# A change to a kernel

A Trainium2 kernel in Tile. Each change is traced through the code before it is run; then its result is given, and at the end why.

## The inputs

From the reference program:

~~~python
D_MODEL = 1024
BATCH = 1
SEQ = 512
DEPTH = 2
DEC_BATCH = 1
DEC_SEQ = 64
PAST_LEN = 512
CHUNK = 64
Q_BLOCK = 128
EPS = 1e-6
N_BRANCH = 3
D_CONV = 512
CONV_W = 3
FOX_HEADS = 8
FOX_HD = 64
FOX_W = FOX_HEADS * FOX_HD
MLA_HEADS = 8
QK_NOPE = 64
QK_ROPE = 32
V_HD = 64
Q_LORA = 384
KV_LORA = 256
MLA_W = MLA_HEADS * V_HD
ROPE_THETA = 10000.0
N_MEM = 256
CA_HEADS = 4
CA_HD = 128
CA_W = CA_HEADS * CA_HD
D_FF = 2816
FFN_CONV_W = 3
IN_SPLITS = (D_CONV, D_CONV, D_CONV, FOX_W, FOX_W, FOX_W, FOX_HEADS, Q_LORA, KV_LORA, QK_ROPE, D_MODEL, D_MODEL, D_MODEL)
D_IN = 3 * D_CONV + 3 * FOX_W + FOX_HEADS + Q_LORA + KV_LORA + QK_ROPE + N_BRANCH * D_MODEL
kernel_name = 'hybrid_streaming_encoder_step'
~~~

The reference program's inputs, by name, type and shape:

~~~text
x_prompt: float32 [1, 512, 1024]
x_sample: float32 [1, 64, 1024]
cache_fox_k: float32 [2, 1, 512, 8, 64]
cache_fox_v: float32 [2, 1, 512, 8, 64]
cache_fox_logf: float32 [2, 1, 512, 8]
cache_mla_ckv: float32 [2, 1, 512, 256]
cache_mla_kr: float32 [2, 1, 512, 32]
state_conv: float32 [2, 1, 2, 512]
state_ffn_conv: float32 [2, 1, 2, 5632]
cache_mem_k: float32 [2, 1, 256, 4, 128]
cache_mem_v: float32 [2, 1, 256, 4, 128]
mem_prompt: float32 [1, 256, 1024]
w_in: float32 [2, 1024, 6824]
b_forget: float32 [2, 8]
conv_w: float32 [2, 3, 512]
g_q_lora: float32 [2, 384]
g_kv_lora: float32 [2, 256]
w_uq: float32 [2, 384, 8, 96]
w_uk: float32 [2, 256, 8, 64]
w_uv: float32 [2, 256, 8, 64]
w_conv_out: float32 [2, 512, 1024]
w_fox_out: float32 [2, 512, 1024]
w_mla_out: float32 [2, 512, 1024]
w_mix_out: float32 [2, 1024, 1024]
g_mem: float32 [2, 1024]
w_ca_q: float32 [2, 1024, 4, 128]
w_ca_k: float32 [2, 1024, 4, 128]
w_ca_v: float32 [2, 1024, 4, 128]
w_ca_o: float32 [2, 4, 128, 1024]
w_up: float32 [2, 1024, 5632]
ffn_conv_w: float32 [2, 3, 5632]
w_down: float32 [2, 2816, 1024]
g_norms: float32 [2, 6, 1024]
~~~

## The kernel

This version passes the check below. Parts that the changes do not touch are left out, as marked.

~~~python
from contextlib import ExitStack
import numpy as np
import concourse.bass as bass
import concourse.tile as tile
from concourse import mybir
from concourse._compat import with_exitstack
F32 = mybir.dt.float32
F32R = mybir.dt.float32r
BF16 = mybir.dt.bfloat16
AF = mybir.ActivationFunctionType
ALU = mybir.AluOpType
AX = mybir.AxisListType
PSUM = bass.MemoryType.PSUM
DRAM = bass.MemoryType.DRAM
P = 128
NP_, NS = 512, 64
NT = NP_ + NS
HALF = ((0, 288), (288, 576))
EPS = 1e-6
DM = 1024
DFF = 2816
NMEM = 256
MLA_SCALE = (64 + 32) ** -0.5
CA_SCALE = 128 ** -0.5
# ... lines 25 to 30 stand in the diff
G_N, G_Q, G_KV, G_MEM, CW, BF, SC, FW, SF = 0, 48, 51, 53, 61, 73, 74, 90, 222
NPAR = 398
FQ, FK, CQ, CKV, CX, CC, CB, GATE, MIX, CAQ, UP, MK, NW8 = 0, 4, 8, 11, 13, 17, 21, 25, 49, 57, 61, 105, 109
class Weights:
    def __init__(self, pieces):
        self.pieces = pieces
    def cols(self, c, n):
        hi, lo = self.pieces[c // 512]
        o = c % 512
        return hi[:, o:o + n], lo[:, o:o + n]
class Kernel:
    def __init__(self, ctx, tc, I, O, L):
        self.tc, self.nc, self.I, self.O, self.L = tc, tc.nc, I, O, L
        nc = self.nc
        e = ctx.enter_context
        self.const = e(tc.tile_pool(name="const", bufs=1))
        self.raw = e(tc.tile_pool(name="raw", bufs=3))
        self.wp = e(tc.tile_pool(name="wp", bufs=10))
        self.hp = e(tc.tile_pool(name="hp", bufs=16))
        self.xp = e(tc.tile_pool(name="xp", bufs=8))
        self.rp = e(tc.tile_pool(name="rp", bufs=1))
        self.sm = e(tc.tile_pool(name="sm", bufs=4))
        self.dram = e(tc.tile_pool(name="scr", bufs=1, space=DRAM))
        self.psum = e(tc.tile_pool(name="psum", bufs=1, space=PSUM))
        self.dtags, self.dcount = DENSE, 0
        c = self.const
        self.ident = c.tile([P, 128], F32, name="ident")
        nc.sync.dma_start(self.ident, I["cst"][:, 0:128])
        self.cos = c.tile([P, NT], F32, name="cos")
        self.sin = c.tile([P, NT], F32, name="sin")
        self.ones = c.tile([P, 128], F32, name="ones")
        nc.vector.memset(self.ones, 1.0)
        self.negh = c.tile([P, 4], F32, name="negh")
        nc.vector.memset(self.negh, -0.5)
        self.identb = c.tile([P, 128], BF16, name="identb")
        nc.vector.tensor_copy(self.identb, self.ident)
        self.masks = c.tile([P, 320], BF16, name="masks")
        mraw = self.raw.tile([P, 1024], F32, tag="raw", name="mraw")
        nc.sync.dma_start(mraw[:, 0:585], I["cst"][:, 128:713])
        nc.vector.tensor_copy(self.masks, mraw[:, 0:320])
        self.bsel = c.tile([P, 259], F32R, name="bsel")
        nc.vector.tensor_copy(self.bsel, mraw[:, 320:579])
        self.bcol = c.tile([P, 6], F32, name="bcol")
        nc.vector.tensor_copy(self.bcol, mraw[:, 579:585])
        self.causal = self.masks[:, 0:128]
        self.chunk = self.masks[:, 128:256]
        self.causal2 = self.masks[:, 256:320]
        self.x_scr = self.dram.tile([8, P, NT], F32, name="x_scr")
# ... lines 79 to 84 stand in the diff
    def bank(self, tag, shape=(P, 512)):
        return self.psum.tile(list(shape), F32, tag=tag, name="ps_" + tag, bufs={"d": 2, "S": 2, "T": 2, "o": 1, "n": 1}[tag])
    def dbank(self):
        self.dcount += 1
        return self.bank(self.dtags[self.dcount % len(self.dtags)])
    def act(self, out, in_, scale=1.0, func=AF.Copy, **k):
        self.nc.scalar.activation(out, in_, func, scale=scale, **k)
    def sub(self, out, a, b):
        self.nc.vector.tensor_tensor(out, a, b, op=ALU.subtract)
    def split(self, hi, lo, src):
        self.act(hi, src)
        self.sub(lo, src, hi.bitcast(F32))
    def split_scaled(self, hi, lo, src, scale):
        self.act(hi, src, scale=scale)
        self.nc.vector.scalar_tensor_tensor(lo, src, scale, hi.bitcast(F32), op0=ALU.mult, op1=ALU.subtract)
    def load_w(self, ap, cols):
        pieces = []
        for c0 in range(0, cols, 1024):
            n0 = min(1024, cols - c0)
            raw = self.raw.tile([P, 1024], F32, tag="raw", name="raw")
            self.nc.sync.dma_start(raw[:, :n0], ap[:, c0:c0 + n0])
            for c in range(0, n0, 512):
                n = min(512, n0 - c)
                hi = self.wp.tile([P, 512], F32R, tag="wh", name="wh")
                lo = self.wp.tile([P, 512], F32R, tag="wl", name="wl")
                self.split(hi[:, :n], lo[:, :n], raw[:, c:c + n])
                pieces.append((hi, lo))
        return Weights(pieces)
    def mm3(self, ps, w, x, first, last):
        mm = self.nc.tensor.matmul
        mm(ps, w[0], x[0], start=first, stop=False)
        mm(ps, w[0], x[1], start=False, stop=False)
        mm(ps, w[1], x[0], start=False, stop=last)
    def dense_half(self, W, c0, M, acts, a, b):
        ps = self.dbank()
        out = ps[:M, :b - a]
        KT = len(acts)
        for kt in range(KT):
            hi, lo = acts[kt]
            K = hi.shape[0]
            wh, wl = W.cols(c0 + kt * M, M)
            self.mm3(out, (wh[:K], wl[:K]), (hi[:, a:b], lo[:, a:b]), kt == 0, kt == KT - 1)
        return out
    def tok_major(self, acts, t0, n, W, c0, N):
        ps = self.dbank()
        out = ps[:n, :N]
        KT = len(acts)
        for kt in range(KT):
            hi, lo = acts[kt]
            self.mm3(out, (hi[:, t0:t0 + n], lo[:, t0:t0 + n]), W.cols(c0 + kt * N, N), kt == 0, kt == KT - 1)
# ... lines 135 to 139 left out
    def rstd(self, acc, n, dim, pool):
        nc = self.nc
        c = 96 if n % 96 == 0 else 128
        ns = n // c
        ps = self.bank("n", [P, 512])
        for j in range(ns):
            nc.tensor.matmul(ps[:c, j:j + 1], acc[:, j * c:(j + 1) * c], self.ones[:, 0:1], start=True, stop=True)
        s = self.sm.tile([P, 4], F32, tag="s", name="s")
        nc.vector.tensor_scalar(s[:c, :ns], ps[:c, :ns], 1.0 / dim, EPS, op0=ALU.mult, op1=ALU.add)
        r = self.sm.tile([P, 4], F32, tag="r", name="r")
        nc.gpsimd.tensor_tensor(r[:c, :ns], s[:c, :ns], self.negh[:c, :ns], op=ALU.pow)
        d = pool.tile([P, 288], F32, tag="nd", name="nd", bufs=1)
        nc.vector.tensor_tensor(
            d[:c, :n].rearrange("p (j c) -> p j c", c=c),
            self.ident[:c, None, :c].to_broadcast([c, ns, c]),
            r[:c, :ns, None].to_broadcast([c, ns, c]),
            op=ALU.mult,
        )
        R = self.bank("n", [P, 512])
        nc.tensor.matmul(R[:, :n], self.ones[:c, :], d[:c, :n], start=True, stop=True)
        return R[:, :n]
    def sumsq_add(self, acc, ap, first, n, pool, eng=None):
        if first:
            self.act(acc, ap, func=AF.Square)
        else:
            q = pool.tile([P, 288], F32, tag="sq", name="sq", bufs=self.nsq)
            self.act(q[:, :n], ap, func=AF.Square)
            (eng or self.nc.vector).tensor_tensor(acc, acc, q[:, :n], op=ALU.add)
    def sums(self, pool, tag, n=2, bufs=4):
        return [pool.tile([P, 288], F32, tag=tag, name=tag, bufs=bufs) for _ in range(n)]
    def square(self, out, ap):
        self.act(out, ap, func=AF.Square)
    def square_pool(self, out, ap):
        self.nc.gpsimd.tensor_tensor(out, ap, ap, op=ALU.mult)
    def sumsq8(self, accs, ap, kt, pool, np_, square=None):
        square = square or self.square
        on_pool = kt in np_
        k = int(on_pool)
        if kt == 7:
            q = pool.tile([P, 288], F32, tag="sq", name="sq", bufs=self.nsq)
            square(q, ap)
            accs.append(q)
        elif kt == (np_[0] if on_pool else min(set(range(8)) - set(np_))):
            square(accs[k], ap)
        else:
            q = pool.tile([P, 288], F32, tag="sq", name="sq", bufs=self.nsq)
            square(q, ap)
# ... lines 187 to 190 left out
    def mean_eps(self, acc):
        nc = self.nc
        ps = self.bank("T")
        for j in range(3):
            for i, t in enumerate(acc):
                nc.tensor.matmul(ps[:96, j:j + 1], t[:, j * 96:(j + 1) * 96], self.ones[:, 0:1],
                                 start=(i == 0), stop=(i == len(acc) - 1))
        s = self.sm.tile([P, 4], F32, tag="s", name="s")
        nc.vector.tensor_scalar(s[:96, 0:3], ps[:96, 0:3], 1.0 / DM, EPS, op0=ALU.mult, op1=ALU.add)
        return s
    def spread(self, r, tag, pool):
        d = pool.tile([P, 288], F32, tag="nd", name="nd", bufs=1)
        self.nc.vector.tensor_tensor(
            d[:96].rearrange("p (j c) -> p j c", c=96),
            self.ident[:96, None, :96].to_broadcast([96, 3, 96]),
            r[:96, 0:3, None].to_broadcast([96, 3, 96]),
            op=ALU.mult,
        )
        R = self.bank(tag)[:, :288]
        self.nc.tensor.matmul(R, self.ones[:96, :], d[:96], start=True, stop=True)
        return R
    def rpow(self, s):
        r = self.sm.tile([P, 4], F32, tag="r", name="r")
        self.nc.gpsimd.tensor_tensor(r[:96, 0:3], s[:96, 0:3], self.negh[:96, 0:3], op=ALU.pow)
        return r
    def apply_h(self, xs, kt, hf, g0, h):
        a, b = HALF[hf]
        g = (self.prm2 or self.prm)[:, g0 + kt:g0 + kt + 1]
        x, (hi, lo) = xs[kt][:, a:b], h[kt]
        self.act(hi[:, a:b], x, scale=g)
        self.nc.vector.scalar_tensor_tensor(lo[:, a:b], x, g, hi[:, a:b].bitcast(F32), op0=ALU.mult, op1=ALU.subtract)
    def set_rstd(self, s, hf, pool):
        a, b = HALF[hf]
        if hf == 0:
            self.rn = self.rp.tile([P, NT], F32, tag="rn", name="rn")
# ... lines 226 to 232 stand in the diff
    def tok_rstd(self, r, n):
        nc = self.nc
        out = self.sm.tile([P, 8], F32, tag="rt", name="rt", bufs=2)
        ps = self.bank("T")
        for tt in range((n + 127) // 128):
            k = min(128, n - tt * 128)
            nc.tensor.matmul(ps[:k, tt:tt + 1], r[0:1, tt * 128:tt * 128 + k], self.ones[0:1, 0:1], start=True, stop=True)
        full = n // 128
        for a in range(0, full, 2):
            nc.vector.tensor_copy(out[:, a:a + 2], ps[:, a:a + 2])
        if n % 128:
            nc.vector.tensor_copy(out[:n % 128, full:full + 1], ps[:n % 128, full:full + 1])
        return out
    def scaled(self, out, ps, a, b):
        self.nc.vector.tensor_tensor(out, ps, self.rn[:ps.shape[0], a:b], op=ALU.mult)
    def boundary(self, xs, m, acc, hf, g1, g2, h, pool):
        nc = self.nc
        a, b = HALF[hf]
        R = self.spread(self.rpow(self.mean_eps(acc)), "n", pool)
        for kt in range(8):
            t = pool.tile([P, 288], F32, tag="nt", name="nt", bufs=3)
            nc.vector.scalar_tensor_tensor(t, m[kt][:, a:b], self.par(g1 + kt), R, op0=ALU.mult, op1=ALU.mult)
            (nc.gpsimd if kt in APOOL else nc.vector).tensor_tensor(xs[kt][:, a:b], xs[kt][:, a:b], t, op=ALU.add)
            if h is not None:
                self.apply_h(xs, kt, hf, g2, h)
        if h is not None:
            self.x_rstd(xs, hf, pool)
    def out_proj(self, load, body, evac, m, finish, pool, skew=SKEW):
        nc = self.nc
        accs = [self.sums(pool, "pacc") for _ in range(2)]
        ws = {}
# ... lines 264 to 269 left out
            self.sumsq8(accs[hf], evac(m2, ps), t, pool, OPOOL)
        for t in range(8 - skew):
            do(t, 0)
            do(t, 1)
        for t in range(8 - skew, 8):
            do(t, 0)
        finish(0, accs[0])
        for t in range(8 - skew, 8):
            do(t, 1)
        finish(1, accs[1])
    def evac_copy(self, m2, ps):
        self.act(m2, ps)
        return m2
    def skewed(self, n, load, do):
        ws = {}
        g = min(SKEW, n)
        for hf in range(2):
            for t in range(g):
                if t not in ws:
                    ws[t] = load(t)
                do(t, hf, ws[t])
        for t in range(g, n):
            w = load(t)
            do(t, 0, w)
            do(t, 1, w)
    def memory_norm(self, mt, pool):
        acc = pool.tile([P, 288], F32, tag="acc", name="acc", bufs=2)
        for kt in range(8):
            if kt == 0:
                self.nc.gpsimd.tensor_tensor(acc[:, :NMEM], mt[:, 0], mt[:, 0], op=ALU.mult)
                continue
# ... lines 301 to 333 stand in the diff
        nc.sync.dma_start(cr, I["ckv_c"][l])
        ck = []
        for kt in range(2):
            hi = pool.tile([P, 512], F32R, tag="ch", name="ch", bufs=2)
            lo = pool.tile([P, 512], F32R, tag="cl", name="cl", bufs=2)
            self.split(hi, lo, cr[:, kt])
            ck.append((hi, lo))
        W = self.load_w(I["ukv"][l, 0], 1024)
        for pr in range(4):
            ps = self.dense_half(W, pr * 256, 128, ck, 0, 512)
            k = pool.tile([P, 2, 512], F32R, tag="k", name="k", bufs=2)
            self.split(k[:, 0], k[:, 1], ps)
            nc.sync.dma_start(self.kc_scr[l][pr].rearrange("k p n -> p k n"), k.bitcast(F32))
        W = self.load_w(I["ukv"][l, 1], 1024)
        for v in range(2):
            vt = pool.tile([P, 2, 4, 256], F32R, tag="vt", name="vt", bufs=2)
            for kt in range(4):
                ps = self.tok_major(ck, kt * 128, 128, W, v * 512, 256)
                self.split_v(vt[:, :, kt].rearrange("p q (s d) -> p q s d", d=64), ps)
            nc.sync.dma_start(self.vc_scr[l][2 * v:2 * v + 2].rearrange("q p k d -> p q k d"), vt.bitcast(F32))
    def split_v(self, vt, src):
        s = src.rearrange("p (q h d) -> p q h d", h=2, d=64)
        n = src.shape[0]
        self.act(vt[:n, :, 0:4:3, :], s)
        self.sub(vt[:n, :, 1:3, :], s, vt[:n, :, 0:4:3, :].bitcast(F32))
    def softmax_rows(self, S, p, nm, sums, i, n):
        nc = self.nc
        nc.vector.tensor_reduce(nm[:, i:i + 1], S, axis=AX.X, op=ALU.max, negate=True)
        nc.scalar.activation(p, S, AF.Exp, bias=nm[:, i:i + 1], scale=1.0, accum_out=sums[:, i:i + 1])
    def attn_head(self, scores, mask, v, par, of, pool):
        nc = self.nc
        mm = nc.tensor.matmul
        nm = self.sm.tile([P, 4], F32, tag="nm", name="nm")
        sums = self.sm.tile([P, 4], F32, tag="sums", name="sums")
        rec = self.sm.tile([P, 4], F32, tag="rec", name="rec")
        ps = []
        for i in range(4):
# ... lines 371 to 375 left out
            self.softmax_rows(S[:, :n], p[:, :n], nm, sums, i, n)
            ps.append(p)
        nc.vector.reciprocal(rec, sums)
        for i in range(4):
            n = 128 * (i + 1)
            nc.vector.tensor_scalar(ps[i][:, :n], ps[i][:, :n], rec[:, i:i + 1], None, op0=ALU.mult)
# ... lines 382 to 405 left out
    def attn_sample(self, scores, mask, vc, vn, of, pool):
# ... lines 407 to 409 left out
        sums = self.sm.tile([P, 4], F32, tag="sums", name="sums")
# ... lines 411 to 413 left out
        for hf, (a, b) in enumerate(HALF):
# ... lines 415 to 419 left out
            Ss.append(S)
        nc.vector.tensor_tensor(nm[:, 2:3], nm[:, 0:1], nm[:, 1:2], op=ALU.min)
        for hf, (a, b) in enumerate(HALF):
            nc.scalar.activation(p[:, a:b], Ss[hf][:, :288], AF.Exp, bias=nm[:, 2:3], scale=1.0,
                                 accum_out=sums[:, hf:hf + 1])
        nc.vector.tensor_tensor(sums[:, 2:3], sums[:, 0:1], sums[:, 1:2], op=ALU.add)
        nc.vector.reciprocal(rec[:, 0:1], sums[:, 2:3])
        nc.vector.tensor_scalar(p, p, rec[:, 0:1], None, op0=ALU.mult)
# ... lines 428 to 432 left out
        hi = pool.tile([P, 512], F32R, tag="pth", name="pth", bufs=self.npt)
        lo = pool.tile([P, 512], F32R, tag="ptl", name="ptl", bufs=self.npt)
# ... lines 435 to 455 left out
    def forget_bias(self, l, z, pool):
        nc, I, O = self.nc, self.I, self.O
# ... lines 458 to 462 left out
        stt(a[r], z[r], -1.0, z[r], op0=ALU.mult, op1=ALU.max)
        e = t("lf_e")
        self.act(e[r], a[r], scale=-1.0, func=AF.Exp)
# ... lines 466 to 470 left out
        nc.vector.tensor_scalar(e[r], e[r], -0.5, 1.0, op0=ALU.mult, op1=ALU.add)
        nc.vector.tensor_tensor(u[r], u[r], e[r], op=ALU.mult)
# ... lines 473 to 475 left out
        nc.gpsimd.dma_start(O["lf"][l], lf[r])
# ... lines 477 to 482 left out
        for src, n in ((lf, 512), (lc, NT)):
            cum = t("cum")
            nc.vector.tensor_tensor_scan(cum[r, :n], zero[r, :n], src[r, :n], 0.0, op0=ALU.add, op1=ALU.add)
# ... lines 486 to 488 left out
            parts.append((n, ch, cl))
# ... lines 490 to 492 left out
    def bias_rows(self, n, ch, cl, g, pool):
# ... lines 494 to 505 left out
        if n == 512:
            self.act(br, place(0, 0, 512), func=AF.Identity, scale=-1.0, bias=col(1))
            self.act(bl, place(2, 0, 512), func=AF.Identity, bias=col(0))
        else:
            for a, b in HALF:
                self.act(br[:, a:b], place(0, a, b), func=AF.Identity, scale=-1.0, bias=col(1))
            ps = place(2, 512, 576)
            for k in range(2):
                self.act(bl[:, 64 * k:64 * k + 64], ps, func=AF.Identity, scale=col(2 + k), bias=col(4 + k))
        return bl, br
    def token_values(self, acts, W, c0, pool, out=None, rt=None):
        vts = []
        for tt in range(5):
            n = 128 if tt < 4 else 64
            ps = self.tok_major(acts, tt * 128, n, W, c0, 256)
            vt = pool.tile([P, 2, 4, 64], F32R, tag="v" if tt < 4 else "v4", name="vt", bufs=5 if tt < 4 else 1)
            if out is not None:
                f = pool.tile([P, 256], F32, tag="vf", name="vf", bufs=2)
                self.act(f[:n], ps, scale=rt[:n, tt:tt + 1])
                ps = f[:n]
                self.nc.gpsimd.dma_start(out[tt * 128:tt * 128 + n], f[:n])
            self.split_v(vt, ps)
            vts.append(vt)
        return vts
    def zero_q(self):
        self.qbd = []
        for i in range(2):
# ... lines 533 to 535 left out
            self.qbd.append(ts)
    def q_blockdiag(self, pr, src, scale):
        hi, lo = self.qbd[pr % 2]
        for s in (slice(0, 64), slice(64, 128)):
            self.split_scaled(hi[s, s], lo[s, s], src[s], scale)
        return hi, lo
    def fox_bias(self, l, h, pool, W=None):
        nc, I = self.nc, self.I
# ... lines 544 to 546 left out
        for a, b in HALF:
            ps = self.dense_half(W, 0, 40, h, a, b)
            self.scaled(krf[0:32, a:b], ps[0:32], a, b)
            nc.vector.tensor_tensor(z[32:40, a:b], ps[32:40], self.rn[32:40, a:b], op=ALU.mult)
# ... lines 551 to 553 left out
        nc.gpsimd.dma_start(self.O["kr"][l], krf[0:32])
        nc.gpsimd.dma_start(self.kr_scr[l], krf[0:32])
        return bias
    def fox(self, l, h, bias, ob):
        nc, tc, I, O = self.nc, self.tc, self.I, self.O
        mm = nc.tensor.matmul
        with tc.tile_pool(name=f"fox{l}", bufs=1, reuse_waits="tile") as pool:
            rt = self.tok_rstd(self.rn, NT)
            for pr in range(4):
                if pr % 2 == 0:
                    W = self.load_w(I["wv"][l, pr // 2], 2048)
                    v = self.token_values(h, W, 0, pool, out=O["fv"][l, pr // 2], rt=rt)
# ... lines 566 to 576 left out
                self.split_scaled(qh, ql, qf[:, 0:512], 0.125)
# ... lines 578 to 585 left out
                nc.gpsimd.dma_start(O["fk"][l, pr], kf)
# ... lines 587 to 599 left out
                for q in range(2):
                    hd = 2 * pr + q
                    rr = slice(64 * q, 64 * q + 64)
                    bl, br = bias[0][hd // 4]
                    b0 = 32 * (hd % 4)
# ... lines 605 to 625 left out
    def rope(self, out, src, n):
        nc = self.nc
        sh = self.xp.tile([P, NT], F32, tag="x", name="rs")
        nc.vector.stream_shuffle(sh[:n], src[:n], list(range(16, 32)) + list(range(16)))
        nc.vector.tensor_tensor(sh[:n], sh[:n], self.sin[:n], op=ALU.mult)
        nc.gpsimd.tensor_tensor(out[:n], src[:n], self.cos[:n], op=ALU.mult)
        nc.vector.tensor_tensor(out[:n], out[:n], sh[:n], op=ALU.add)
    def mla(self, l, h, oc):
        nc, tc, I, O = self.nc, self.tc, self.I, self.O
        mm = nc.tensor.matmul
        with tc.tile_pool(name=f"lat{l}", bufs=1, reuse_waits="tile") as lp:
            with tc.tile_pool(name=f"latt{l}", bufs=1, reuse_waits="tile") as pool:
                cq, ckv, krp, krs = self.latents(l, h, lp, pool)
            self.conv(l, h, self.o_scr[l][0], CONV_AT[-1])
            with tc.tile_pool(name=f"mla{l}", bufs=1, reuse_waits="tile") as pool:
                self.mla_heads(l, h, cq, ckv, krp, krs, oc, pool)
    def latents(self, l, h, lp, pool):
        nc, I, O = self.nc, self.I, self.O
        if True:
            def latent(t0, n, g0, dim, tag, out=None):
                f = [pool.tile([P, NT], F32, tag=tag + "f", name="latf", bufs=n) for i in range(n)]
                accs = [pool.tile([P, 288], F32, tag="acc", name="acc", bufs=2) for _ in range(2)]
# ... lines 648 to 655 left out
                for hf, (a, b) in enumerate(HALF):
                    R = self.rstd(accs[hf], b - a, dim, pool)
                    for i in range(n):
                        nc.vector.scalar_tensor_tensor(f[i][:, a:b], f[i][:, a:b], self.par(g0 + i), R, op0=ALU.mult, op1=ALU.mult)
# ... lines 660 to 666 left out
            ckv = latent(CKV, 2, G_KV, 256, "ckvn", out=O["ckv"][l])
# ... lines 668 to 673 left out
            for dst, src in ((krp[:, 0:512], krr[:, 0:512]), (krs[:, 0:512], cr), (krs[:, 512:], krr[:, 512:])):
                self.act(dst[0:32], src)
                self.act(dst[32:64], src)
                self.sub(dst[64:96], src, dst[0:32].bitcast(F32))
            return cq, ckv, krp, krs
    def mla_heads(self, l, h, cq, ckv, krp, krs, oc, pool):
        nc, I, O = self.nc, self.I, self.O
        mm = nc.tensor.matmul
        if True:
            Wk = self.load_w(I["ukv"][l, 0], 1024)
            Wv = self.load_w(I["ukv"][l, 1], 1024)
            for g in range(2):
# ... lines 686 to 688 left out
                for a, b in HALF:
                    ps = self.dense_half(W, 0, 128, cq, a, b)
                    self.act(qf[:, a:b], ps, scale=MLA_SCALE)
# ... lines 692 to 698 left out
                for pq in range(2):
                    pr = 2 * g + pq
                    qr = pool.tile([96, 2 * NT], F32R, tag="qr", name="qr", bufs=1)
                    for k, src in enumerate((rh, rl, rh)):
                        r = slice(32 * k, 32 * k + 32)
                        sa = src[64 * pq:64 * pq + 32].bitcast(F32)
                        sb = src[64 * pq + 32:64 * pq + 64].bitcast(F32)
# ... lines 706 to 718 left out
                    for a, b in HALF:
                        e = min(b, 512)
                        ps = self.dense_half(Wq, 0 if pq == 0 else 384, 128, cq, a, b)
                        self.split_scaled(qh[:, a:e], ql[:, a:e], ps[:, :e - a], MLA_SCALE)
# ... lines 723 to 747 left out
                           start=False, stop=last)
                    self.attn_sample(sscores, None, lambda j: vs[:, j], v[4][:64, pq].rearrange("p s d -> p (s d)"), of, pool)
                    nc.sync.dma_start(oc[pr], of)
                    if pr in CONV_AT:
                        self.conv(l, h, self.o_scr[l][0], CONV_AT[pr])
    def conv_taps(self, y, u, w0, ntap):
        stt = self.nc.vector.scalar_tensor_tensor
        self.act(y, u[:, 2:580], scale=self.par(w0 + 2 * ntap))
        stt(y, u[:, 1:579], self.par(w0 + ntap), y, op0=ALU.mult, op1=ALU.add)
        stt(y, u[:, 0:578], self.par(w0), y, op0=ALU.mult, op1=ALU.add)
    def pads(self, u, col):
        self.nc.gpsimd.tensor_copy(u[:, 0:2], self.par(col, 2))
        self.nc.gpsimd.tensor_copy(u[:, 514:516], self.par(col + 2, 2))
    def state(self, dst, u):
        self.nc.gpsimd.tensor_copy(dst[:, 0:2], u[:, 512:514])
        self.nc.gpsimd.tensor_copy(dst[:, 2:4], u[:, 578:580])
    def begin(self, h, bpool):
        nc, tc, I = self.nc, self.tc, self.I
        with tc.tile_pool(name="n0", bufs=1, reuse_waits="tile") as pool:
            mt = pool.tile([P, 8, NMEM], F32, name="mt")
            with tc.tile_pool(name="lat", bufs=1, reuse_waits="tile") as lp:
                self.cached_latents(0, lp)
                W = self.load_w(I["krff"][0], 320)
                xs = []
                for kt in range(8):
                    xs.append(self.xp.tile([P, NT], F32, tag="x", name="x"))
                    nc.sync.dma_start(xs[kt], I["xT"][kt])
                nc.sync.dma_start(mt, I["memT"])
                nc.sync.dma_start(self.cos, I["cst"][:, 713:1289])
                nc.sync.dma_start(self.sin, I["cst"][:, 1289:1865])
                for hf in range(2):
                    for kt in range(8):
# ... lines 780 to 790 stand in the diff
        with self.tc.tile_pool(name=f"fb{l}", bufs=1, reuse_waits="tile") as pool:
            bias = self.fox_bias(l, h, pool) if l else self.begin(h, pool)
            self.fox(l, h, bias, self.o_scr[l][1])
        self.mla(l, h, self.o_scr[l][2])
    def conv(self, l, h, scr, js):
        nc, O = self.nc, self.O
        for j in js:
            if j == 0:
                self.cst = self.sm.tile([P, 4, 4], F32, tag="cst", name="cst", bufs=1)
                self.rsq = self.xp.tile([P, NT], F32, tag="x", name="rsq")
                nc.vector.tensor_tensor(self.rsq, self.rn, self.rn, op=ALU.mult)
            st = self.cst
            cc = self.xp.tile([P, NT], F32, tag="x", name="cc")
            cb = self.xp.tile([P, NT], F32, tag="x", name="cb")
            u = self.xp.tile([P, 580], F32, tag="x", name="u")
            y = self.xp.tile([P, 580], F32, tag="x", name="y")
            self.pads(u, SC + 4 * j)
            W = self.w8(l, CC + j)
            for a, b in HALF:
                nc.vector.tensor_tensor(cc[:, a:b], self.dense_half(W, 0, 128, h, a, b), self.rsq[:, a:b], op=ALU.mult)
            W = self.w8(l, CX + j)
            for a, b in HALF:
                ps = self.dense_half(W, 0, 128, h, a, b)
                e = min(b, 512)
                nc.vector.tensor_tensor(u[:, a + 2:e + 2], ps[:, :e - a], cc[:, a:e], op=ALU.mult)
                if b > 512:
                    nc.vector.tensor_tensor(u[:, 516:580], ps[:, 512 - a:], cc[:, 512:], op=ALU.mult)
            W = self.w8(l, CB + j)
            for a, b in HALF:
                self.scaled(cb[:, a:b], self.dense_half(W, 0, 128, h, a, b), a, b)
            self.conv_taps(y[:, 0:578], u, CW + j, 4)
            self.state(st[:, j], u)
            nc.vector.tensor_tensor(cb[:, 0:512], cb[:, 0:512], y[:, 0:512], op=ALU.mult)
            nc.vector.tensor_tensor(cb[:, 512:], cb[:, 512:], y[:, 514:578], op=ALU.mult)
            nc.sync.dma_start(scr[j], cb)
            if j == 3:
                nc.gpsimd.dma_start(O["conv"][l], st)
    def merge(self, l, h, pool):
        nc, I, O = self.nc, self.I, self.O
# ... lines 830 to 839 left out
        mf = [pool.tile([P, NT], F32, tag="mf", name="mf", bufs=8) for _ in range(8)]
# ... lines 841 to 843 left out
        for br in range(3):
            src = []
            for j in range(4):
                f = self.xp.tile([P, NT], F32, tag="x", name="of")
                nc.sync.dma_start(f, self.o_scr[l][br][j])
                c = pair("mhl" if br == 1 else "cp")
                self.split(c[0], c[1], f)
                src.append(c)
            for j in range(8):
# ... lines 853 to 856 left out
                for a, b in HALF:
                    ps = self.dense_half(Wy, (j % 2) * 512, 128, src, a, b)
                    if br == 0:
                        nc.vector.tensor_tensor(mf[j][:, a:b], ps, sg[:, a:b], op=ALU.mult)
                    else:
                        nc.vector.tensor_tensor(tm[:, a:b], ps, sg[:, a:b], op=ALU.mult)
                        nc.gpsimd.tensor_tensor(mf[j][:, a:b], mf[j][:, a:b], tm[:, a:b], op=ALU.add)
                if br == 2:
                    c = (pool.tile([P, NT], F32R, tag="mhl", name="mh", bufs=16),
                         pool.tile([P, NT], F32R, tag="mhl", name="ml", bufs=16))
                    for a, b in HALF:
                        self.split(c[0][:, a:b], c[1][:, a:b], mf[j][:, a:b])
                    mhl.append(c)
        return mhl
    def cross(self, l, h, oh, pool):
        nc, I = self.nc, self.I
# ... lines 873 to 875 left out
        def qdo(t, hf, W):
            a, b = HALF[hf]
            ps = self.dense_half(W, 0, 128, h, a, b)
            f = pool.tile([P, 288], F32, tag="nt", name="nt", bufs=3)
            self.scaled(f, ps, a, b)
            self.split_scaled(qs[t][0][:, a:b], qs[t][1][:, a:b], f, CA_SCALE)
        self.skewed(4, lambda t: self.w8(l, CAQ + t), qdo)
        def mem(k_ap, v_ap):
            out = []
            for tag, ap in (("mk", k_ap), ("mv", v_ap)):
# ... lines 886 to 890 left out
                out.append((hi, lo))
            return out
        for pr in range(2):
            mk, mv = mem(self.mk_scr[l][2 * pr:2 * pr + 2].rearrange("h p m -> p h m"),
                         self.mv_scr[l][:, :, 256 * pr:256 * pr + 256].rearrange("t p d -> p t d"))
            for q in range(2):
                hd = 2 * pr + q
                qh, ql = qs[hd]
                nm = self.sm.tile([P, 4], F32, tag="nm", name="nm")
                sums = self.sm.tile([P, 4], F32, tag="sums", name="sums")
                rec = self.sm.tile([P, 4], F32, tag="rec", name="rec")
                ps = []
                for i2 in range(2):
                    S = self.bank("S", [P, 2, 256])
                    p = pool.tile([P, 2, 256], F32, tag="p", name="p", bufs=4)
                    for k in range(2):
                        c = slice(128 * (2 * i2 + k), 128 * (2 * i2 + k) + 128)
                        self.mm3(S[:, k], (qh[:, c], ql[:, c]), (mk[0][:, q], mk[1][:, q]), True, True)
                    nc.vector.tensor_reduce(nm[:, 2 * i2:2 * i2 + 2], S, axis=AX.X, op=ALU.max, negate=True)
                    for k in range(2):
                        i = 2 * i2 + k
                        nc.scalar.activation(p[:, k], S[:, k], AF.Exp, bias=nm[:, i:i + 1], scale=1.0,
                                             accum_out=sums[:, i:i + 1])
                    ps.append(p)
                nc.vector.reciprocal(rec, sums)
                for i in range(4):
                    nc.vector.tensor_scalar(ps[i // 2][:, i % 2], ps[i // 2][:, i % 2], rec[:, i:i + 1], None, op0=ALU.mult)
                pts = []
                for j in range(2):
# ... lines 920 to 925 left out
                    pts.append((hi, lo))
                o = self.bank("o", [P, 512])
                d = slice(128 * q, 128 * q + 128)
                for j in range(2):
                    self.mm3(o, (mv[0][:, j, d], mv[1][:, j, d]), pts[j], j == 0, j == 1)
                self.split(oh[hd][0][:, 0:512], oh[hd][1][:, 0:512], o)
            mk, mv = mem(I["mem_kc"][l, pr], I["mem_vc"][l, pr])
            nm = self.sm.tile([P, 4], F32, tag="nm", name="nm")
            sums = self.sm.tile([P, 4], F32, tag="sums", name="sums")
# ... lines 935 to 937 left out
            for q in range(2):
                qh, ql = qs[2 * pr + q]
                self.mm3(S[:64, q], (qh[:, 512:], ql[:, 512:]), (mk[0][:, q], mk[1][:, q]), True, True)
            nc.vector.tensor_reduce(nm[:64, 0:2], S[:64], axis=AX.X, op=ALU.max, negate=True)
            for q in range(2):
                nc.scalar.activation(p[:64, q], S[:64, q], AF.Exp, bias=nm[:64, q:q + 1], scale=1.0,
                                     accum_out=sums[:64, q:q + 1])
            nc.vector.reciprocal(rec[:64, 0:2], sums[:64, 0:2])
            for q in range(2):
                nc.vector.tensor_scalar(p[:64, q], p[:64, q], rec[:64, q:q + 1], None, op0=ALU.mult)
# ... lines 948 to 956 left out
            for j in range(2):
                c = slice(128 * j, 128 * j + 128)
                self.mm3(o[:, :256], (hi[:, c], lo[:, c]), (mv[0][:, j], mv[1][:, j]), j == 0, j == 1)
# ... lines 960 to 966 left out
    def ffn(self, l, h, m, xs, finish, pool):
        nc, I, O = self.nc, self.I, self.O
# ... lines 969 to 980 left out
        def done(j, us):
            ys = []
            for k in range(2):
# ... lines 984 to 987 left out
                ys.append(y)
            self.act(ys[0][:, 0:578], ys[0][:, 0:578], func=AF.Gelu_apprx_tanh)
            t = pool.tile([P, NT], F32, tag="at", name="at", bufs=1)
            nc.vector.tensor_tensor(t[:, 0:512], ys[0][:, 0:512], ys[1][:, 0:512], op=ALU.mult)
            nc.vector.tensor_tensor(t[:, 512:], ys[0][:, 514:578], ys[1][:, 514:578], op=ALU.mult)
# ... lines 993 to 1007 left out
        def down(j0, j1):
# ... lines 1009 to 1012 left out
            if j1 == 22:
                nc.gpsimd.dma_start(O["ffn"][l], st)
# ... lines 1015 to 1030 left out
            for j, (us, W) in enumerate(pre):
                emit(j, hf, W, us)
        for j, (us, W) in enumerate(pre):
            done(j, us)
        todo = list(STAGES)
        for j in range(g, 22):
            pair(j)
            if todo and j == todo[0][1]:
                down(*todo.pop(0))
        down(*todo.pop(0))
    def run(self):
        nc, tc, I, O = self.nc, self.tc, self.I, self.O
        self.prms, self.prm2 = [], None
        for l in range(self.L):
            t = self.const.tile([P, FW], F32, name=f"prm{l}")
            nc.sync.dma_start(t, I["par"][l, :, :FW])
            self.prms.append(t)
        self.npt, self.nsq = 2, 2
        self.zero_q()
        self.prm = self.prms[0]
        h = self.new_h()
        for l in range(self.L):
            self.mixers(l, h)
            with tc.tile_pool(name=f"mix{l}", bufs=1, reuse_waits="tile") as pool:
                mhl = self.merge(l, h, pool)
                m = [pool.tile([P, NT], F32, tag="mf", name="m", bufs=8) for _ in range(8)]
                xs = []
                for kt in range(8):
                    t = self.xp.tile([P, NT], F32, tag="x", name="x")
                    nc.sync.dma_start(t, (I["xT"] if l == 0 else self.x_scr)[kt])
                    xs.append(t)
                h = self.new_h()
# ... lines 1063 to 1068 stand in the diff
                self.cross(l, h, oh, pool)
                m = [pool.tile([P, NT], F32, tag="cq", name="m", bufs=8) for _ in range(8)]
                h = self.new_h()
                wy = {}
                def load_o(t):
                    if t % 2 == 0:
                        wy[0] = self.load_w(I["w4"][l, 12 + t // 2], 1024)
                    return wy[0]
                self.out_proj(load_o, lambda t, W, hf: self.dense_half(W, (t % 2) * 512, 128, oh, *HALF[hf]),
                              self.evac_copy, m,
                              lambda hf, acc: self.boundary(xs, m, acc, hf, G_N + 24, G_N + 32, h, pool), pool, skew=8)
            with tc.tile_pool(name=f"ffn{l}", bufs=1, reuse_waits="tile") as pool:
                m = [pool.tile([P, NT], F32, tag="mf", name="m", bufs=8) for _ in range(8)]
                h2 = self.new_h() if l + 1 < self.L else None
                prm = self.prms[min(l + 1, self.L - 1)]
                def finish(hf, acc):
                    a, b = HALF[hf]
                    self.prm2 = prm
                    self.boundary(xs, m, acc, hf, G_N + 40, G_N, h2, pool)
                    self.prm2 = None
                    dst = self.x_scr if h2 is not None else O["yT"]
                    for kt in range(8):
                        nc.sync.dma_start(dst[kt, :, a:b], xs[kt][:, a:b])
                self.ffn(l, h, m, xs, finish, pool)
                h = h2
            if l + 1 < self.L:
                self.prm = self.prms[l + 1]
def _tiles(W, n=128):
    K, M = W.shape
    return W.reshape(K // P, P, M // n, n).transpose(2, 1, 0, 3).reshape(M // n, P, K // P * n)
def _feat(v):
    return v.reshape(-1, P).T
def layouts(i):
    L = i["w_in"].shape[0]
# ... lines 1103 to 1105 left out
    d["memT"] = i["mem_prompt"][0].T.reshape(8, P, NMEM).transpose(1, 0, 2)
# ... lines 1107 to 1110 left out
    for l in range(L):
# ... lines 1112 to 1114 left out
        per["w8"].append(np.concatenate(
            [_tiles(w[:, s]) for s in (fq, fk, cq, ckv, cx, cc, cb, ga, gb, gc)]
            + [_tiles(i["w_mix_out"][l]), _tiles(i["w_ca_q"][l].reshape(DM, 512)), upt,
               _tiles(i["w_ca_k"][l].reshape(DM, 512))]))
        per["krff"].append(_tiles(np.concatenate([w[:, kr], w[:, ff]], axis=1), 40)[0])
        per["wv"].append(_tiles(w[:, fv], 256))
        per["wcav"].append(_tiles(i["w_ca_v"][l].reshape(DM, 512), 256))
        w4 = np.concatenate([_tiles(i[k][l].reshape(512, DM)) for k in ("w_conv_out", "w_fox_out", "w_mla_out", "w_ca_o")])
        per["w4"].append(w4.reshape(16, 2, P, 512).transpose(0, 2, 1, 3).reshape(16, P, 1024))
# ... lines 1124 to 1126 left out
        per["uq"].append(uq.reshape(3, 2, P, 384).transpose(0, 2, 1, 3).reshape(3, P, 768))
        uk = _tiles(i["w_uk"][l].reshape(256, 512)).transpose(1, 0, 2).reshape(P, 1024)
        uv = _tiles(i["w_uv"][l].reshape(256, 512), 256).transpose(1, 0, 2).reshape(P, 1024)
        per["ukv"].append(np.stack([uk, uv]))
        per["down"].append(_tiles(i["w_down"][l]))
# ... lines 1132 to 1136 left out
        per["par"].append(np.concatenate(
# ... lines 1138 to 1142 left out
    d["fox_kc"] = i["cache_fox_k"][:, 0].reshape(L, 512, 4, P).transpose(0, 2, 3, 1)
    d["fox_vc"] = i["cache_fox_v"][:, 0].reshape(L, 4, P, 4, 2, 64).transpose(0, 3, 2, 1, 4, 5)
    d["logf_c"] = i["cache_fox_logf"][:, 0].transpose(0, 2, 1)
    d["ckv_c"] = i["cache_mla_ckv"][:, 0].reshape(L, 512, 2, P).transpose(0, 3, 2, 1)
    d["kr_c"] = i["cache_mla_kr"][:, 0].transpose(0, 2, 1)
    d["mem_kc"] = i["cache_mem_k"][:, 0].reshape(L, NMEM, 2, 2, P).transpose(0, 2, 4, 3, 1)
    d["mem_vc"] = i["cache_mem_v"][:, 0].reshape(L, 2, P, 2, 256).transpose(0, 3, 2, 1, 4)
# ... lines 1150 to 1167 left out
def out_shapes(L):
    return {"yT": (8, P, NT), "fk": (L, 4, P, NT), "fv": (L, 2, NT, 256), "lf": (L, 8, NT), "ckv": (L, P, 2, NT),
            "kr": (L, 32, NT), "conv": (L, P, 4, 4), "ffn": (L, P, 44, 4), "mk": (L, 4, P, NMEM), "mv": (L, 2, P, 512)}
def results(r, L):
    def ps(a):
        return a[:, None, :NP_], a[:, None, NP_:]
    y = r["yT"].reshape(DM, NT).T
    fk = ps(r["fk"].reshape(L, 8, 64, NT).transpose(0, 3, 1, 2))
    fv = ps(r["fv"].reshape(L, 2, NT, 4, 64).transpose(0, 2, 1, 3, 4).reshape(L, NT, 8, 64))
    lf = ps(r["lf"].transpose(0, 2, 1))
    ckv = ps(r["ckv"].transpose(0, 3, 2, 1).reshape(L, NT, 256))
    kr = ps(r["kr"].transpose(0, 2, 1))
    def st(a, n):
        a = a.reshape(L, P, n, 2, 2).transpose(3, 0, 4, 2, 1).reshape(2, L, 1, 2, n * P)
        return a[0], a[1]
    conv, ffn = st(r["conv"], 4), st(r["ffn"], 44)
    mk = r["mk"].transpose(0, 3, 1, 2)[:, None]
    mv = r["mv"].reshape(L, 1, NMEM, 4, P)
    out = (y[None, :NP_], y[None, NP_:], fk[0], fv[0], lf[0], ckv[0], kr[0], conv[0], ffn[0], mk, mv,
# ... lines 1187 to 1189 left out
def hybrid_encoder(ctx: ExitStack, tc: tile.TileContext, I, O, L):
    Kernel(ctx, tc, I, O, L).run()
def kernel(**inputs):
# ... lines 1193 to 1196 left out
    L = inputs["w_in"].shape[0]
    data = layouts(inputs)
    nc = _bacc.Bacc("TRN2", target_bir_lowering=False, num_devices=1)
    I = {k: nc.dram_tensor(f"in_{k}_dram", v.shape, F32, kind="ExternalInput").ap() for k, v in data.items()}
    O = {k: nc.dram_tensor(f"out_{k}_dram", s, F32, kind="ExternalOutput").ap() for k, s in out_shapes(L).items()}
    with _tile.TileContext(nc) as tc:
        hybrid_encoder(tc, I, O, L)
    r = _run(nc, [{f"in_{k}_dram": v for k, v in data.items()}], core_ids=[0])
    return results({k: r.results[0][f"out_{k}_dram"] for k in O}, L)
~~~

## The check

Each version is built for the chip and then run in the instruction-level simulator with its race detector on. The run must end, and the outputs must be finite and agree with the reference within bounds. A version can fail by a data race, a semaphore race, a deadlock, NaN or inf, wrong values, a read of memory that it has not written, or a refusal by the build. The simulator fills memory that was never written with NaN and refuses most reads of bytes that still belong to an earlier tile. Tile gives a tile its slot at its first write; tiles of one tag take their slots in the order in which the code first writes them, while other ready work may be reordered; a deadlock over slots is found when the kernel is built.

## Change 1, to the kernel above

~~~diff
--- before.py
+++ after.py
@@ -25,6 +25,7 @@
 SKEW = 4
 CONV_AT = {11: (0,), -1: (1,), 0: (2,), 2: (3,)}
 GEARLY = 3
+LAT_AT, MEM_AT = (1,), ((0, 1), (), ())
 STAGES, NACT = ((0, 4), (4, 9), (9, 14), (14, 18), (18, 22)), 14
 APOOL, XPOOL, OPOOL = (0, 1, 2, 3), (0, 1, 2, 3, 4), (0, 1, 2, 3, 4)
 DENSE, ATTN = ("d", "d", "S", "S"), ("d", "d", "n")
@@ -79,6 +80,7 @@
         self.mk_scr = [self.dram.tile([4, P, NMEM], F32, name=f"mk_scr{l}") for l in range(L)]
         self.mv_scr = [self.dram.tile([2, P, 512], F32, name=f"mv_scr{l}") for l in range(L)]
         self.o_scr = [[self.dram.tile([4, P, NT], F32, name=f"o_scr{l}{k}") for k in range(3)] for l in range(L)]
+        self.rm_scr = self.dram.tile([P, NMEM + 2], F32, name="rm_scr")
         self.kr_scr = [self.dram.tile([32, NT], F32, name=f"kr_scr{l}") for l in range(L)]
         self.kc_scr = [self.dram.tile([4, 2, P, 512], F32, name=f"kc_scr{l}") for l in range(L)]
         self.vc_scr = [self.dram.tile([4, P, 4, 256], F32, name=f"vc_scr{l}") for l in range(L)]
@@ -226,7 +228,7 @@
         self.act(self.rn[:, a:b], self.spread(self.rpow(s), "o", pool))
     def x_rstd(self, xs, hf, pool, square=None):
         a, b = HALF[hf]
-        acc = self.sums(pool, "acc", 1, 2) if square or not XPOOL else self.sums(pool, "acc", bufs=3)
+        acc = self.sums(pool, "acc", 1, 2) if square or not XPOOL else self.sums(pool, "acc", bufs=2)
         for kt in range(8):
             self.sumsq8(acc, xs[kt][:, a:b], kt, pool, () if square else XPOOL, square)
         self.set_rstd(self.mean_eps(acc), hf, pool)
@@ -301,33 +303,46 @@
             q = pool.tile([P, 288], F32, tag="sq", name="sq", bufs=self.nsq)
             self.nc.gpsimd.tensor_tensor(q[:, :NMEM], mt[:, kt], mt[:, kt], op=ALU.mult)
             self.nc.vector.tensor_tensor(acc[:, :NMEM], acc[:, :NMEM], q[:, :NMEM], op=ALU.add)
-        rm = pool.tile([P, NMEM], F32, name="rm")
-        self.act(rm, self.rstd(acc, NMEM, DM, pool))
-        return rm, self.tok_rstd(rm, NMEM)
-    def memory(self, l, mt, rm, rt, pool):
+        rm = pool.tile([P, NMEM + 2], F32, name="rm")
+        self.act(rm[:, :NMEM], self.rstd(acc, NMEM, DM, pool))
+        self.nc.vector.tensor_copy(rm[:, NMEM:NMEM + 2], self.tok_rstd(rm[:, :NMEM], NMEM)[:, 0:2])
+        return rm
+    def memory(self, l, src, rm, page, stage):
         nc, I, O = self.nc, self.I, self.O
         mn = []
         for kt in range(8):
             g = self.prms[l][:, G_MEM + kt:G_MEM + kt + 1]
-            hi = pool.tile([P, NMEM], F32R, tag="mh", name="mh", bufs=8)
-            lo = pool.tile([P, NMEM], F32R, tag="ml", name="ml", bufs=8)
-            self.split_scaled(hi, lo, mt[:, kt], g)
+            t = page()
+            hi, lo = t[:, 0:NMEM], t[:, NMEM:2 * NMEM]
+            self.split_scaled(hi, lo, src(kt), g)
             mn.append((hi, lo))
-        f = pool.tile([P, 4, NMEM], F32, tag="mf", name="mf", bufs=2)
         for hd in range(4):
             W = self.w8(l, MK + hd)
             ps = self.dense_half(W, 0, 128, mn, 0, NMEM)
-            nc.vector.tensor_tensor(f[:, hd], ps, rm, op=ALU.mult)
-        for dst in (self.mk_scr[l], O["mk"][l]):
-            nc.gpsimd.dma_start(dst.rearrange("h p m -> p h m"), f)
-        f = pool.tile([P, 2, 512], F32, tag="mf", name="mf", bufs=2)
+            f = stage()
+            nc.vector.tensor_tensor(f, ps, rm[:, :NMEM], op=ALU.mult)
+            nc.sync.dma_start(self.mk_scr[l][hd], f)
+        nc.gpsimd.dma_start(O["mk"][l], self.mk_scr[l])
         for v in range(2):
             W = self.load_w(I["wcav"][l, v], 2048)
             for tt in range(2):
                 ps = self.tok_major(mn, tt * 128, 128, W, 0, 256)
-                self.act(f[:, tt, v * 256:(v + 1) * 256], ps, scale=rt[:, tt:tt + 1])
-        for dst in (self.mv_scr[l], O["mv"][l]):
-            nc.gpsimd.dma_start(dst.rearrange("t p d -> p t d"), f)
+                f = stage()
+                self.act(f, ps, scale=rm[:, NMEM + tt:NMEM + tt + 1])
+                nc.sync.dma_start(self.mv_scr[l][tt, :, v * 256:(v + 1) * 256], f)
+        nc.gpsimd.dma_start(O["mv"][l], self.mv_scr[l])
+    def memory_again(self, l, pool):
+        rm = pool.tile([P, NMEM + 2], F32, name="rm")
+        self.nc.sync.dma_start(rm, self.rm_scr)
+        mt = []
+        for i in range(2):
+            mt.append(self.raw.tile([P, 1024], F32, tag="raw", name="raw"))
+            self.nc.sync.dma_start(mt[i].rearrange("p (k m) -> p k m", m=NMEM), self.I["memT"][:, 4 * i:4 * i + 4])
+        def page():
+            return pool.tile([P, NT], F32R, tag="cp", name="mh", bufs=8)
+        def stage():
+            return pool.tile([P, 288], F32, tag="nt", name="mf", bufs=3)[:, :NMEM]
+        self.memory(l, lambda kt: mt[kt // 4][:, kt % 4 * NMEM:kt % 4 * NMEM + NMEM], rm, page, stage)
     def cached_latents(self, l, pool):
         nc, I = self.nc, self.I
         cr = pool.tile([P, 2, 512], F32, tag="cr", name="cr", bufs=1)
@@ -780,11 +795,14 @@
                         self.apply_h(xs, kt, hf, G_N, h)
                     self.x_rstd(xs, hf, pool, self.square_pool)
                 bias = self.fox_bias(0, h, bpool, W)
-                rm, rt = self.memory_norm(mt, pool)
-                for l in range(1, self.L):
+                rm = self.memory_norm(mt, pool)
+                nc.sync.dma_start(self.rm_scr, rm)
+                for l in LAT_AT:
                     self.cached_latents(l, lp)
-                for l in range(self.L):
-                    self.memory(l, mt, rm, rt, pool)
+                for l in MEM_AT[0]:
+                    self.memory(l, lambda kt: mt[:, kt], rm,
+                                lambda: pool.tile([P, 512], F32R, tag="mh", name="mh", bufs=8),
+                                lambda: pool.tile([P, NMEM], F32, tag="mf", name="mf", bufs=4))
         self.nsq = 3
         return bias
     def mixers(self, l, h):
@@ -1063,6 +1081,8 @@
                 self.out_proj(lambda t: self.w8(l, MIX + t),
                               lambda t, W, hf: self.dense_half(W, 0, 128, mhl, *HALF[hf]), self.evac_copy, m,
                               lambda hf, acc: self.boundary(xs, m, acc, hf, G_N + 8, G_N + 16, h, pool), pool)
+                for k in MEM_AT[1 + l]:
+                    self.memory_again(k, pool)
             with tc.tile_pool(name=f"ca{l}", bufs=1, reuse_waits="tile") as pool:
                 oh = [(pool.tile([P, NT], F32R, tag="oh", name="ohh", bufs=8),
                        pool.tile([P, NT], F32R, tag="oh", name="ohl", bufs=8)) for _ in range(4)]
~~~

### Trace

1. Hunks in diff order.
- H1: adds `LAT_AT = (1,)`, `MEM_AT = ((0, 1), (), ())`.
- H2: adds DRAM tile `rm_scr`, [128, 258] fp32.
- H3: `x_rstd` without `square`: tag "acc" goes from bufs=3 to bufs=2, with two tiles per call.
- H4a: `memory_norm`: `rm` becomes [128, 258]; columns 256:258 get a VectorE copy of the `tok_rstd` result (tag "rt", PSUM tag "T").
- H4b: `memory` takes `src`, `page`, `stage`; hi and lo share one tile; `f` is staged per block and sent on the sync queue to `mk_scr`/`mv_scr`; outputs become DRAM-to-DRAM copies on gpsimd.
- H4c: new `memory_again` (tags "raw", "cp", "nt").
- H5: `begin` stores `rm` to `rm_scr`, loops over `LAT_AT` and `MEM_AT[0]`; tag "mh" [128, 512] F32R bufs=8, tag "mf" [128, 256] bufs=4.
- H6: `run` calls `memory_again` for `MEM_AT[1 + l]`.

2. H1, H6, H4c. L = DEPTH = 2. The old `range(1, 2)` is (1,), equal to `LAT_AT`; the old `range(2)` is (0, 1), equal to `MEM_AT[0]`. In `run`, l=0 indexes `MEM_AT[1]` and l=1 indexes `MEM_AT[2]`, both in range and both empty. `memory_again` is never traced, so `rm_scr` is written once and never read.

3. H3: which calls are touched? `XPOOL` is non-empty, so the second branch runs when `square` is None. `begin` passes `self.square_pool` and keeps `sums(pool, "acc", 1, 2)`. `boundary` calls `self.x_rstd(xs, hf, pool)` when `h is not None`: twice in mix, twice in ca, twice in ffn of layer 0. `out_proj` uses "pacc", a separate tag.

4. Do two slots deadlock? Call hf=0 makes tiles A0, A1. With `np_` = (0,1,2,3,4): kt=0 is on_pool, k=1, `kt == np_[0]`, so `square(accs[1], ap)` first writes A1 (slot 0). kt=1..4 square into "sq" tiles; the adds stand in lines 187 to 190, which are left out. kt=5 equals `min({5,6,7})` and first writes A0 (slot 1). kt=6 uses "sq"; kt=7 appends an "sq" tile to the list. `mean_eps` reads A0, A1 and that tile in 9 matmuls into bank "T". Two "acc" tiles are live, two slots exist.
Call hf=1 makes B0, B1. B1's first write is a ScalarE Square that needs a slot, freed by the hf=0 `mean_eps` matmuls. Those matmuls depend only on hf=0 squares, adds, a "T" bank and `ones`, all traced earlier than B1's write. The release of A never needs anything traced after B1, so the wait resolves; only overlap is lost. The last call in each pool behaves the same way, with at most two calls per pool in the printed lines.

5. Is "acc" used with another bufs in these pools? The printed `merge`, `cross` and `ffn` lines show no such tag. Pool "n0" and `latent` use bufs=2 as before, in their own pools. Space falls by 1152 bytes per partition in each touched pool.

6. H4a: are all 258 columns of `rm` written before they are read? `self.act(rm[:, :NMEM], ...)` writes 0:256 from `R[:, :256]`. `tok_rstd(rm[:, :NMEM], 256)` loops tt=0,1 with k=128 and reads `r[0:1, 0:128]`, `r[0:1, 128:256]`, inside the written part; it writes `ps[:128, 0:2]`. full=2, so a=0 copies `out[:, 0:2]`; 256 % 128 = 0 skips the tail. The new copy reads exactly `[:, 0:2]` and writes `rm[:, 256:258]`. Its VectorE neighbour is the copy that wrote `out`; the Trainium skill, "VectorE: DVE Perf Modes", warns that a same-engine read-after-write needs a semaphore, and both accesses go through the tracked "rt" tile, from which Tile generates that wait. The chain rm[0:256], matmul, rt, rm[256:258] is in trace order and has no cycle. `dma_start(self.rm_scr, rm)` follows, fp32 to fp32, shapes equal.

7. H4b, pages. kt=0..7 takes eight "mh" tiles with bufs=8. `split_scaled` writes hi in 0:256 on ScalarE, then lo in 256:512 on VectorE while reading `hi.bitcast(F32)` from the same tile at disjoint columns; both SBUF inputs start at partition 0. All eight stay live through layer 0: 8 of 8. Layer 1's kt=0 page needs a slot released by layer 0's last `tok_major` (v=1, tt=1), traced earlier. Its weights come through `load_w`, whose splits are also traced before layer 1's pages, and tag "wh" needs 4 pieces of 10. In `dense_half`, `K = hi.shape[0]` is 128 and `hi[:, 0:256]` spans the slice; `tok_major` reads `hi[:, 0:128]` and `hi[:, 128:256]` relative to each slice, so lo at tt=1 is tile columns 384:512, in bounds. The operands keep dtype F32R, written by compute engines.

8. H4b, keys. hd=0..3: `ps` is [128, 256], `f` is [128, 256], `rm[:, :256]` matches; one PSUM input only. `mk_scr[l][hd]` is [128, 256], the layout that the old "h p m -> p h m" produced. Four DMAs cover all of `mk_scr[l]`.

9. H4b, values. (v,tt) = (0,0), (0,1), (1,0), (1,1) write `mv_scr[l][tt, :, 0:256]` or `256:512`, rows of 1 KiB, covering [2, 128, 512]. The scale `rm[:, 256+tt:257+tt]` is the old `rt[:, tt:tt+1]`, an fp32 [128,1] SBUF pointer. Sixteen "mf" tiles rotate over 4 slots: tile 5 (l=0, v=0, tt=0) waits for the DMA of tile 1, tile 16 for that of tile 12. Each DMA depends only on its own `f`. Can the sync queue block a weight load behind a store? A store waits on compute fed by loads traced before it, so the queue advances.

10. DRAM-to-DRAM copy: can `nc.gpsimd.dma_start(O["mk"][l], self.mk_scr[l])` start before the four sync-queue stores land? The Trainium skill, "DMA: Bandwidth & Descriptors", states that a DMA reading what another wrote must wait on its completion semaphore, whatever the queue. `mk_scr[l]` is a tile of `self.dram`, so writes and read enter its access history in trace order, and the four stores precede the read: Tile places waits on the gpsimd issue. The removed gpsimd stores carried the edges to `cross`; the reads in `mem(self.mk_scr[l][...])` now hang on the sync stores through the same tile. Shapes: (4,128,256) and (2,128,512) on both sides, fp32, no cast, contiguous 512 KiB, far from descriptor limits. Each output slice has one writer.

11. Space in "n0", per partition. Old: mh 8 KiB + ml 8 KiB + mf 2×4 KiB = 24 KiB. New: mh 8×2 KiB + mf 4×1 KiB = 20 KiB, `rm` up by 8 bytes plus padding. The total shrinks. PSUM tags and `dbank` call counts are unchanged.

12. Weighing. No step reached a fault. The bufs cut leaves two slots for two live tiles, with release depending only on earlier work (step 4). The riskiest new access is the gpsimd read of `mk_scr`/`mv_scr` after sync-queue stores, closed by their allocation as `self.dram.tile(...)` and the trace order in `memory`. Lines 187 to 190 are unseen and carry a residual risk for step 4. The forecast is a pass.

Verdict before the run: it passes the check (chance of passing: 85 in 100).

### Result

The version passed the check.

## Why change 1 passed

A near version read memory that it had not written, or went out of bounds:

~~~text
RuntimeError: Attempt to read data for sbuf tensor rm_556 (id: 116) accessed memory that's partially uninitialized
~~~

From that version to this one:

~~~diff
--- before.py
+++ after.py
@@ -81,5 +81,5 @@
         self.mv_scr = [self.dram.tile([2, P, 512], F32, name=f"mv_scr{l}") for l in range(L)]
         self.o_scr = [[self.dram.tile([4, P, NT], F32, name=f"o_scr{l}{k}") for k in range(3)] for l in range(L)]
-        self.rm_scr = self.dram.tile([P, NMEM + 8], F32, name="rm_scr")
+        self.rm_scr = self.dram.tile([P, NMEM + 2], F32, name="rm_scr")
         self.kr_scr = [self.dram.tile([32, NT], F32, name=f"kr_scr{l}") for l in range(L)]
         self.kc_scr = [self.dram.tile([4, 2, P, 512], F32, name=f"kc_scr{l}") for l in range(L)]
@@ -229,5 +229,5 @@
     def x_rstd(self, xs, hf, pool, square=None):
         a, b = HALF[hf]
-        acc = self.sums(pool, "acc", 1, 2) if square or not XPOOL else self.sums(pool, "acc", bufs=3)
+        acc = self.sums(pool, "acc", 1, 2) if square or not XPOOL else self.sums(pool, "acc", bufs=2)
         for kt in range(8):
             self.sumsq8(acc, xs[kt][:, a:b], kt, pool, () if square else XPOOL, square)
@@ -304,5 +304,5 @@
             self.nc.gpsimd.tensor_tensor(q[:, :NMEM], mt[:, kt], mt[:, kt], op=ALU.mult)
             self.nc.vector.tensor_tensor(acc[:, :NMEM], acc[:, :NMEM], q[:, :NMEM], op=ALU.add)
-        rm = pool.tile([P, NMEM + 8], F32, name="rm")
+        rm = pool.tile([P, NMEM + 2], F32, name="rm")
         self.act(rm[:, :NMEM], self.rstd(acc, NMEM, DM, pool))
         self.nc.vector.tensor_copy(rm[:, NMEM:NMEM + 2], self.tok_rstd(rm[:, :NMEM], NMEM)[:, 0:2])
@@ -333,5 +333,5 @@
         nc.gpsimd.dma_start(O["mv"][l], self.mv_scr[l])
     def memory_again(self, l, pool):
-        rm = pool.tile([P, NMEM + 8], F32, name="rm")
+        rm = pool.tile([P, NMEM + 2], F32, name="rm")
         self.nc.sync.dma_start(rm, self.rm_scr)
         mt = []
~~~

The change was most exposed at `nc.sync.dma_start(self.rm_scr, rm)`, a new read of the whole `rm` tile. The rule comes from the check and its message: a plain DMA's read of an SBUF tile may cover only bytes that were written to that tile. `memory_norm` writes columns 0:256 with `self.act(rm[:, :NMEM], ...)` and columns 256:258 with `tensor_copy(rm[:, NMEM:NMEM + 2], ...)`. The line `rm = pool.tile([P, NMEM + 2], F32, name="rm")` makes the tile 258 columns wide, exactly the written range.

The near version allocated `[P, NMEM + 8]`, 264 columns, for `rm` and `rm_scr`, with the same two writes. Columns 258:264, six per partition, had no writer. The only other difference, `bufs=3` for tag "acc" in `x_rstd`, does not touch `rm`. The message names `rm_556` as "partially uninitialized". It does not name the instruction, but the DMA is the only read that reaches those columns: the other reads, `rm[:, :NMEM]` and `rm[:, NMEM + tt:NMEM + tt + 1]` for tt = 0, 1, stay below column 258.

In the kernel before the change, `rm` was [P, NMEM], written whole by `self.act(rm, ...)`, and no DMA read it. On a chip (not run) the six stale columns would only have reached `rm_scr`, whose one reader, `memory_again`, is never traced with `MEM_AT[1]` and `MEM_AT[2]` empty.

The trace in hindsight. Step 6 decided it: 256 + 2 = 258 columns written before the whole-tile DMA. Step 12 ranked the gpsimd read of `mk_scr`/`mv_scr` as riskiest; the near version's run points instead at the access of step 6. 

Step 4 rested on the left-out end of `sumsq8`, and step 5 on the printed parts of `merge`, `cross` and `ffn` alone. The pass settles both for the build: two "acc" slots give no slot deadlock. The race detector also raised nothing on the DRAM-to-DRAM copies of step 10; that holds for the simulator only. `memory_again` with a non-empty entry is not run.

To carry over. When a change widens a tile to pack extra columns and adds a DMA of the whole tile, add up the column ranges written before that DMA and compare the sum with the allocated width.
